# A change to a kernel

A Trainium2 kernel in Tile for eight cores. Each change is traced through the code before it is run; then its result is given, and at the end why.

## The inputs

From the reference program:

~~~python
D_MODEL = 2048
BATCH = 1
SEQ = 256
DEPTH = 2
N_A_LAYERS = (DEPTH + 1) // 2
N_B_LAYERS = DEPTH - N_A_LAYERS
RET_HEADS = 8
RET_DK = D_MODEL // RET_HEADS
RET_DV = 2 * RET_DK
RET_VDIM = RET_HEADS * RET_DV
RET_CHUNK = 128
ROPE_BASE = 10000.0
GN_EPS = 1e-5
ATT_HEADS = 16
ATT_DH = D_MODEL // ATT_HEADS
MOBA_BLOCK = 256
MOBA_TOPK = 3
MOBA_QCHUNK = 16
REL_BUCKETS = 32
REL_MAX_DIST = 1024
D_FF = 4 * D_MODEL
PLE_DIM = 256
RMS_EPS = 1e-6
NEG_INF = -1e30
kernel_name = "yoco_retention_moba_hybrid"
_drawn_inputs = setup_float32
def setup_float32(seed: int = 0) -> dict:
    key = jax.random.key(0)
    ks = jax.random.split(key, 20)
    f32 = jnp.float32
    def normal(k, shape, fan_in):
        return jax.random.normal(k, shape, f32) * (fan_in ** -0.5)
    def gain(k, shape):
        return 1.0 + 0.02 * jax.random.normal(k, shape, f32)
    ret_cols = 2 * D_MODEL + 2 * RET_VDIM
    return {
        "x": jax.random.normal(ks[0], (BATCH, SEQ, D_MODEL), f32),
        "p": jax.random.normal(ks[1], (DEPTH, BATCH, SEQ, PLE_DIM), f32),
        "ret_norm_g": gain(ks[2], (N_A_LAYERS, D_MODEL)),
        "ret_w_in": normal(ks[3], (N_A_LAYERS, D_MODEL, ret_cols), D_MODEL),
        "ret_w_out": normal(ks[4], (N_A_LAYERS, RET_VDIM, D_MODEL), RET_VDIM),
        "kv_norm_g": gain(ks[5], (D_MODEL,)),
        "w_kv": normal(ks[6], (D_MODEL, 2 * D_MODEL), D_MODEL),
        "att_norm_g": gain(ks[7], (N_B_LAYERS, D_MODEL)),
        "att_w_q": normal(ks[8], (N_B_LAYERS, D_MODEL, D_MODEL), D_MODEL),
        "att_w_o": normal(ks[9], (N_B_LAYERS, D_MODEL, D_MODEL), D_MODEL),
        "rel_bias": 0.5 * jax.random.normal(ks[10], (REL_BUCKETS, ATT_HEADS), f32),
        "mlp_norm_g": gain(ks[11], (DEPTH, D_MODEL)),
        "mlp_w_up": normal(ks[12], (DEPTH, D_MODEL, D_FF), D_MODEL),
        "mlp_w_down": normal(ks[13], (DEPTH, D_FF, D_MODEL), D_FF),
        "ple_norm_g": gain(ks[14], (DEPTH, D_MODEL)),
        "ple_w_up": normal(ks[15], (DEPTH, PLE_DIM, D_MODEL), PLE_DIM),
        "ple_w_gate": normal(ks[16], (DEPTH, D_MODEL, D_MODEL), D_MODEL),
        "final_norm_g": gain(ks[17], (D_MODEL,)),
    }
def setup_float32(seed=0):
    import zlib
    import numpy as np
    out = dict(_drawn_inputs(seed))
    spreads = {}
    factors = {'kv_norm_g': 8.0,
     'att_norm_g': 8.0,
     'mlp_norm_g': 2.77,
     'ple_norm_g': 42.32,
     'final_norm_g': 8.08}
    for name, (base, spread) in spreads.items():
        noise = np.random.default_rng([zlib.crc32(name.encode()), seed]).standard_normal(out[name].shape)
        drawn = base * np.exp(spread * noise) if base else spread * noise
        out[name] = __import__('jax').numpy.asarray(drawn.astype(out[name].dtype))
    for name, factor in factors.items():
        out[name] = (out[name] * factor).astype(out[name].dtype)
    return out
def setup_inputs():
    return {k: jnp.asarray(v).astype(jnp.bfloat16) for k, v in setup_float32(0).items()}
~~~

## The kernel

This version passes the check below. Parts that the changes do not touch are left out, as marked.

~~~python
import heapq
import math
import numpy as np
import ml_dtypes
import concourse.bass as bass
from concourse import mybir
A8 = ("core_a", "core_b", "hbm")
BF = mybir.dt.bfloat16
F32 = mybir.dt.float32
FH = mybir.dt.float16
U32 = mybir.dt.uint32
I32 = mybir.dt.int32
ACT = mybir.ActivationFunctionType
OP = mybir.AluOpType
AX = mybir.AxisListType
G = [list(range(8))]
ET = mybir.EngineType
def input_shard_spec():
    return {
        "ret_w_out": (None, A8, None),
        "att_w_q": (None, None, A8),
        "att_w_o": (None, None, A8),
# ... lines 23 to 31 left out
    half = 128
# ... lines 33 to 55 left out
def kernel(tc, ins, outs):
    nc = tc.nc
    out = outs[0]
    V, S, T, PL, SY = nc.vector, nc.scalar, nc.tensor, nc.gpsimd, nc.sync
# ... lines 60 to 64 left out
    wscr = nc.dram_tensor("t5_scratch", [2, 384], BF)
    pid = SY.partition_id()
    clk = [0.0]
# ... lines 68 to 77 left out
    ):
        def mm_tile(name):
            return pp.tile([128, 512], F32, name=name, tag="mm")
        def sm_tile(shape, dt, name):
            return pq.tile(shape, dt, name=name, tag="sm")
        ts, tt, stt = V.tensor_scalar, V.tensor_tensor, V.scalar_tensor_tensor
        def defer(ns, fn):
            seq[0] += 1
            heapq.heappush(pend, (clk[0] + ns, seq[0], fn))
        def run_due():
            while pend and pend[0][0] <= clk[0]:
                heapq.heappop(pend)[2]()
        def pm(out_, lhsT, rhs, **kw):
            T.matmul(out_, lhsT, rhs, **kw)
            clk[0] += 0.514 * int(np.prod(rhs.shape[1:]))
        def ptr(out_, in_, eye_):
            T.transpose(out_, in_, eye_)
            clk[0] += 66
        def mm(out_, lhsT, rhs, **kw):
            run_due()
            pm(out_, lhsT, rhs, **kw)
        def idle_to(t):
            n = int((t - clk[0]) * 0.75 / 131)
            if n >= 3:
                ps = mm_tile("idle")
                for _ in range(n):
                    T.matmul(ps[:, 0:256], warm[:, 0:128], warm[:], start=True, stop=True)
            clk[0] = max(clk[0], t)
        def until(flag):
            while not flag():
                due, _, fn = heapq.heappop(pend)
                idle_to(due)
                fn()
# ... lines 111 to 113 left out
        def need(ev):
            until(lambda: ev.ready is not None)
            while pend and pend[0][0] <= ev.ready:
                due, _, fn = heapq.heappop(pend)
                idle_to(due)
                fn()
            idle_to(ev.ready)
            return ev.tile
# ... lines 122 to 124 left out
        def wdma(out_, in_):
# ... lines 126 to 133 left out
            if gate_dep:
                tc.add_manual_dep(
# ... lines 136 to 140 left out
            if dep is not None:
                tc.add_manual_dep(
# ... lines 143 to 148 left out
        warm = cp.tile([128, 256], BF, name="warm")
        V.memset(warm[:], 0.0)
        eye = cp.tile([128, 128], BF, name="eye")
        SY.dma_start(out=eye[:], in_=eye_d[:, :])
        graw = cp.tile([64, 128], BF, name="graw")
        xt = ap_.tile([128, 2, 2048], BF, name="xt", tag="xt")
        x3 = ins["x"][0].rearrange("(h p) d -> p h d", p=128)
        win = ins["ret_w_in"][0].rearrange("(k p) n -> p k n", p=128)
        wqk = wp.tile([128, 16, 512], BF, name="wqk", tag="W0")
        wv = wp.tile([128, 16, 512], BF, name="wv", tag="W1")
        wg = wp.tile([128, 16, 512], BF, name="wg", tag="W2")
# ... lines 160 to 162 left out
        trig = cp.tile([128, 512], FH, name="trig")
        dec = cp.tile([128, 256], FH, name="dec")
# ... lines 165 to 180 left out
        xs = ap_.tile([128, 2, 256], BF, name="xs")
        SY.dma_start(out=xs[:], in_=x3[:, :, bass.ds(pid * 256, 256)])
        b16 = cp.tile([128, 514], BF, name="b16")
        J, oneh, one1 = b16[:, 0:128], b16[0:32, 128:512], b16[:, 512:513]
        rel = cp.tile([32, 2], BF, name="rel")
        pin = ap_.tile([128, 4, 256], BF, name="pin")
        pup = cp.tile([128, 4, 256], BF, name="pup")
        gfin = cp.tile([128, 256], BF, name="gfin")
        def load_small():
            SY.dma_start(out=b16[:], in_=b16_d[:, :])
            SY.dma_start(out=rel[:], in_=ins["rel_bias"][:, :])
            SY.dma_start(out=graw[16:32, :], in_=ins["kv_norm_g"].rearrange("(k p) -> k p", p=128))
            SY.dma_start(out=graw[32:48, :], in_=ins["att_norm_g"][0].rearrange("(k p) -> k p", p=128))
            SY.dma_start(out=graw[48:52, :], in_=ins["mlp_norm_g"].rearrange("l (k p) -> (l k) p", p=128))
            SY.dma_start(out=graw[52:56, :], in_=ins["ple_norm_g"].rearrange("l (k p) -> (l k) p", p=128))
        def load(dst, src, nk, cols, kstep=2, cstep=256):
            for c0 in range(0, cols, cstep):
                for k0 in range(0, nk, kstep):
                    wdma(dst[:, k0 : k0 + kstep, c0 : c0 + cstep], src[:, k0 : k0 + kstep, c0 : c0 + cstep])
        def kpn(a):
            return a.rearrange("(k p) n -> p k n", p=128)
        ups, dns, gates = [], [], []
        def load_up(layer, tags):
            src = kpn(ins["mlp_w_up"][layer])
            for i in range(2):
                t = wp.tile([128, 16, 512], BF, name=f"up{layer}{i}", tag=tags[i])
                load(t, src[:, :, 512 * i : 512 * i + 512], 16, 512)
                ups.append(t)
        def load_dn0(tags):
            src = ins["mlp_w_down"][0].rearrange("(r k p) n -> p (r k) n", p=128, k=8)
            for i in range(2):
                t = wp.tile([128, 8, 1024], BF, name=f"dn0{i}", tag=tags[i])
                for c in range(0, 1024, 256):
                    for k in (0, 4):
                        wdma(t[:, k : k + 4, c : c + 256], src[:, bass.ds(pid * 8 + k, 4), 1024 * i + c : 1024 * i + c + 256])
                dns.append(t)
        def load_dn1(tags):
            src = ins["mlp_w_down"][1].rearrange("(r g m p) n -> g p r m n", r=8, g=2, p=128)
            for g in range(2):
                t = wp.tile([128, 32, 256], BF, name=f"dn1{g}", tag=tags[g])
                for r in range(8):
                    wdma(t[:, 4 * r : 4 * r + 4, :], src[g, :, r, :, bass.ds(pid * 256, 256)])
                dns.append(t)
        def load_gate(layer):
            t = wp.tile([128, 16, 256], BF, name=f"gate{layer}", tag=["G0", "W2"][layer])
            load(t, kpn(ins["ple_w_gate"][layer]), 16, 256)
            gates.append(t)
        wo = wp.tile([128, 4, 2048], BF, name="wo", tag="W3")
        load_small()
        load(wo, kpn(ins["ret_w_out"][0]), 4, 2048)
        def load_p(l):
            sl = slice(2 * l, 2 * l + 2)
            SY.dma_start(out=pin[:, sl, :], in_=ins["p"][l, 0].rearrange("(h p) d -> p h d", p=128))
            SY.dma_start(out=pup[:, sl, :], in_=ins["ple_w_up"][l].rearrange("(k p) n -> p k n", p=128))
        load_p(0)
        load_up(0, ["U0", "U1"])
        def rsqrt(x, nm, between=()):
            between = list(between)
            def other():
                if between:
                    between.pop(0)()
            n = x.shape[1]
            y = kp.tile([128, n], F32, name="ry" + nm, tag=f"ry{n}", bufs=8)
            a = kp.tile([128, n], F32, name="ra" + nm, tag=f"ra{n}", bufs=4)
            cols = [slice(i, i + 1) for i in range(n)]
            ts(y[:].bitcast(I32), x.bitcast(I32), -0.5, float(0x5F3759DF), OP.mult, OP.add)
            other()
            for c in (3.0, 12.0):
                for i in cols:
                    stt(a[:, i], y[:, i], x[:, i], y[:, i], OP.mult, OP.mult)
                other()
                for i in cols:
                    stt(y[:, i], a[:, i], c, y[:, i], OP.subtract, OP.mult)
                if c == 3.0:
                    other()
            while between:
                other()
            return y
        def mean_sq(ev, nm, scale, eps):
            ms = kp.tile([128, 1], F32, name="ms" + nm, tag="ms", bufs=4)
            ev, c = (ev[1], 64) if isinstance(ev, tuple) else (ev, 128)
            n = ev.shape[2] - c
            mj = kp.tile([128, 8, n], F32, name="mj" + nm, tag=f"mj{n}", bufs=4)
            ts(mj[:], ev[:, :, c : c + n], scale, eps, OP.mult, OP.add, accum_out=ms[:])
            return ms
        def scaled_rsqrt(ev, nm, half):
            return rsqrt(mean_sq(ev, nm, cA[:, half : half + 1], cB[:, half : half + 1])[:], nm)
        block = []
        def close_block():
            if block:
                block.pop()[0].__exit__(None, None, None)
        def open_block(dests):
            close_block()
            cm = tc.collective(replica_groups=G, shared_outs=[d for _, d in dests], sems=len(dests), stream=f"s{len(opened) % 2}")
            opened.append(1)
            cc = cm.__enter__()
            block.append((cm, cc, {n: (sem, d) for sem, (n, d) in zip(cc.sems, dests)}))
        opened = []
        def exchange(ev, name, src, lat, **pattern):
            _, cc, dests = block[0]
            recv, dst = dests.pop(name)
            inc = cc.remote_dma_broadcast_einops(dst, src, remote_sem=recv, **(pattern or dict(repeat="R p f -> S p R f")))
            cc.wait_inc(recv, inc, acquire=[dst], **(dict(acquire_for_writing=[src]) if pattern else {}))
            ev.trigger = cc.last_trigger
            ev.tile = dst
            ev.ready = clk[0] + lat
        def ev_dest(name, half, n=129):
            return name, kp.tile([128, 8, n], F32, name=name, tag=f"ev{half}", bufs=2)[:]
        def ev_split(name, half):
            t = kp.tile([128, 8, 129], F32, name=name, tag=f"ev{half}", bufs=2)[:].rearrange("p r f -> p (r f)")
            return [(name + "ab"[i], t[:, a:b].rearrange("p (r f) -> p r f", r=8)) for i, (a, b) in enumerate(((0, 512), (512, 1032)))]
        def big(name, tag, shape=(2, 8, 256), dt=FH):
            return ap_.tile([128, *shape], dt, name=name, tag=tag)
        class Send:
            def __init__(self, h, half, nm, dt, gcol, tscale, split=False):
                self.split = split
                self.h, self.half, self.nm, self.dt, self.gcol, self.tscale = h, half, nm, dt, gcol, tscale
                self.pay = kp.tile([128, 129], F32, name="pay" + nm, tag=f"pay{half}")
                self.first = Ev()
                self.sq = kp.tile([128, 2, 128], BF, name="sq" + nm, tag="sq", bufs=3)
            def part(self, m):
                o = self.pay[:].bitcast(self.dt)[:, m * 128 : m * 128 + 128]
                S.activation(self.sq[:, m, :], self.h[:, m, :], ACT.Square)
                if self.gcol is None:
                    tt(o, self.h[:, m, :], self.tscale, OP.mult)
                else:
                    stt(o, self.h[:, m, :], gT[:, self.gcol + m : self.gcol + m + 1], self.tscale, OP.mult, OP.mult)
                if self.split and m == 0:
                    exchange(self.first, "ev" + self.nm + "a", self.pay[:, 0:64], 3300)
            def go(self, delay, after=None):
                ev = Ev()
                def fin():
                    ss = sm_tile([128, 1], F32, "ss" + self.nm)
                    for m in range(2):
                        pm(ss[:], self.sq[:, m, :], one1, start=(m == 0), stop=(m == 1))
                    S.copy(self.pay[:, 128:129], ss[:])
                    if self.split:
                        exchange(ev, "ev" + self.nm + "b", self.pay[:, 64:129], 2200)
                        ev.tile = (self.first.tile, ev.tile)
                    else:
                        exchange(ev, "ev" + self.nm, self.pay[:], 3300)
                    if after is not None:
                        after()
                defer(delay, fin)
                return ev
        def bcast(s, nm, keep=False):
            dt = F32 if keep else FH
            dg = kp.tile([128, 128], dt, name="dg" + nm, tag="dgf" if keep else "dg", bufs=2)
            ts(dg[:], eyef if keep else eyeh[:], s, None, OP.mult)
            sb = cp.tile([128, 128], F32, name="sb" + nm) if keep else kp.tile([128, 128], F32, name="sb" + nm, tag="sb", bufs=6)
            def fin():
                pb = sm_tile([128, 128], F32, "pb" + nm)
                pm(pb[:], ones[:] if keep else onesh[:], dg[:], start=True, stop=True)
                S.copy(sb[:], pb[:])
            return sb, fin
        def rhs_of(ev, k):
            if isinstance(ev, tuple):
                return ev[k % 2].bitcast(FH)[:, k // 2, 0:128]
            return ev.bitcast(FH)[:, k // 2, (k % 2) * 128 : (k % 2) * 128 + 128]
# ... lines 340 to 342 left out
        gT = cp.tile([128, 64], F32, name="gT")
# ... lines 344 to 346 left out
        eyef32 = cp.tile([128, 128], F32, name="eyef32")
        V.tensor_copy(eyef32[:], eye[:])
        eyef = eyef32[:]
        ones = cp.tile([128, 128], F32, name="ones")
        V.memset(ones[:], 1.0)
        eyeh = cp.tile([128, 128], FH, name="eyeh")
        V.tensor_copy(eyeh[:], eye[:])
        onesh = cp.tile([128, 128], FH, name="onesh")
        V.memset(onesh[:], 1.0)
        xT = ap_.tile([128, 16, 256], BF, name="xT", tag="xT")
        ssq4 = cp.tile([128, 2, 4], F32, name="ssq4")
        junk = ap_.tile([128, 2, 2048], BF, name="junk", tag="ub0")
        def x_transposes(c):
            tp = [sm_tile([128, 2, 256], BF, f"tp{c}{e}") for e in range(2)]
            for j in range(4):
                for h in range(2):
                    k = 4 * c + j
                    ptr(tp[j % 2][:, j // 2, h * 128 : h * 128 + 128], xt[:, h, k * 128 : k * 128 + 128], eye[:])
            for j in range(4):
                k = 4 * c + j
                if j % 2:
                    S.activation(xT[:, k, :], tp[1][:, j // 2, :], ACT.Copy, scale=gT[:, k : k + 1])
                else:
                    ts(xT[:, k, :], tp[0][:, j // 2, :], gT[:, k : k + 1], None, OP.mult)
        def x_squares(c):
            cs = slice(512 * c, 512 * c + 512)
            S.activation(junk[:, 0, cs], xt[:, 0, cs], ACT.Square, accum_out=ssq4[:, 0, c : c + 1])
            stt(junk[:, 1, cs], xt[:, 1, cs], 1.0, xt[:, 1, cs], OP.mult, OP.mult, accum_out=ssq4[:, 1, c : c + 1])
        qp = [mm_tile("qp"), mm_tile("kp")]
        ssq = cp.tile([128, 2], F32, name="ssq")
# ... lines 377 to 397 left out
        s0h = cp.tile([128, 2], F32, name="s0h")
        ts(s0h[:], s0[:], 0.5, None, OP.mult)
        s0v = cp.tile([128, 2], F32, name="s0v")
        ts(s0v[:], s0[:], 1.0 / 16, None, OP.mult)
        tt0 = cp.tile([128, 2], F32, name="tt0")
# ... lines 403 to 413 left out
        def rotary():
            rw = ap_.tile([128, 4, 2, 256], F32, name="rw", tag="ub1")
# ... lines 416 to 421 left out
            for i in range(2):
# ... lines 423 to 426 left out
                r = ap_.tile([128, 2, 256], FH, name=f"rot{i}", tag=f"rot{i}")
# ... lines 428 to 432 left out
        t2 = cp.tile([128, 2], F32, name="t2")
        tt(t2[:], tt0[:], tt0[:], OP.mult)
        cA = cp.tile([128, 2], F32, name="cA")
        cB = cp.tile([128, 2], F32, name="cB")
        cE = cp.tile([128, 2], F32, name="cE")
        cF = cp.tile([128, 2], F32, name="cF")
        ts(cE[:], t2[:], 1024.0 / 2048, None, OP.mult)
        ts(cF[:], t2[:], 1024e-6, None, OP.mult)
        cC = cp.tile([128, 2], F32, name="cC")
        cD = cp.tile([128, 2], F32, name="cD")
# ... lines 443 to 447 left out
        def scores0():
            qT, kT = rot
            scA, scB = mm_tile("scA"), mm_tile("scB")
            for c in range(2):
                pm(scA[:, 0:256], kT[:, c, 0:128], qT[:, c, :], start=(c == 0), stop=(c == 1))
            for c in range(2):
                pm(scB[:, 0:128], kT[:, c, 128:256], qT[:, c, 128:256], start=(c == 0), stop=(c == 1))
            sA = ap_.tile([128, 256], FH, name="sA")
            sB = ap_.tile([128, 128], FH, name="sB")
            tt(sA[:], scA[:, 0:256], dec[:], OP.mult)
            tt(sB[:], scB[:, 0:128], dec[:, 0:128], OP.mult)
            scored.extend([sA, sB])
# ... lines 460 to 463 left out
        vt = ap_.tile([128, 2, 512], FH, name="vt")
# ... lines 465 to 468 left out
        st2 = cp.tile([128, 2, 6], F32, name="st2")
        mv2 = cp.tile([128, 2, 2], F32, name="mv2")
        ve2 = cp.tile([128, 2], F32, name="ve2")
        nb2 = cp.tile([128, 2], F32, name="nb2")
# ... lines 473 to 488 left out
        def ret_yn(i):
            yns[i] = kp.tile([128, 512], FH, name=f"yn{i}", tag="k1", bufs=8)
            S.activation(yns[i][:], ys[i][:], ACT.Identity, scale=gn[0][:, i : i + 1], bias=nb2[:, i : i + 1])
        class RetGate:
            def __init__(self, h):
                self.h, self.turned = h, 0
                self.th = kp.tile([128, 512], FH, name=f"th{h}", tag="k1", bufs=8)
                self.yg = kp.tile([128, 512], FH, name=f"yg{h}", tag="k1", bufs=8)
                self.po = kp.tile([128, 512], FH, name=f"po{h}", tag="k1", bufs=8)
                self.nm = f"1{h}"
# ... lines 499 to 510 left out
                def turn():
                    tp = sm_tile([128, 256], FH, f"otp{h}{c}")
                    for i in range(2):
                        ptr(tp[:, i * 128 : i * 128 + 128], yg[:, 256 * c + i * 128 : 256 * c + i * 128 + 128], eyeh[:])
                    if c == 0:
                        S.copy(self.po[:, cs], tp[:])
                    else:
                        V.tensor_copy(self.po[:, cs], tp[:])
                    self.turned += 1
# ... lines 520 to 540 left out
            def total(self):
                rs, nm, half = need(self.rs), self.nm, self.h
                h = ap_.tile([128, 2, 128], F32, name="h" + nm, tag=f"h{half}", bufs=2)
# ... lines 544 to 566 left out
        G_KV, G_ATT, G_MLP, G_PLE = 16, 32, 48, 52
        xsT = ap_.tile([128, 2, 256], BF, name="xsT")
# ... lines 569 to 574 left out
        pT = ap_.tile([128, 2, 2, 256], BF, name="pT")
        def small_p(l):
            tpp = mm_tile(f"tpp{l}")[:].bitcast(BF).rearrange("p (c m t) -> p c m t", c=2, m=2)[:, 0]
            for h in range(2):
                for k in range(2):
                    ptr(tpp[:, k, h * 128 : h * 128 + 128], pin[:, 2 * l + h, k * 128 : k * 128 + 128], eye[:])
            S.copy(pT[:, l], tpp)
            pu = late[f"pu{l}"] = ap_.tile([128, 2, 256], FH, name=f"pu{l}")
            def fin():
                pp0 = mm_tile(f"pp{l}")
                for i in range(2):
                    sl = slice(i * 128, i * 128 + 128)
                    for k in range(2):
                        a, b = (pup[:, k, sl], pT[:, 0, k, :]) if l == 0 else (pT[:, 1, k, sl], pup[:, 2 + k, :])
                        pm(pp0[:, i * 256 : i * 256 + 256], a, b, start=(k == 0), stop=(k == 1))
                S.activation(pu[:].rearrange("p m t -> p (m t)"), pp0[:], ACT.Copy, scale=0.5)
            defer(1200 + 800 * l, fin)
# ... lines 592 to 594 left out
        wvec = cp.tile([2, 384], BF, name="wvec")
# ... lines 596 to 599 left out
        Tb = cp.tile([128, 2, 256], BF, name="Tb")
        SY.dma_start(out=Tb[:], in_=bass.AP(wscr, 0, [[1, 128], [384, 2], [1, 256]]))
        wkv = wp.tile([128, 16, 512], BF, name="wkv", tag="W2")
        wqo = wp.tile([128, 2, 16, 256], BF, name="wqo", tag="W3")
        kvsrc = kpn(ins["w_kv"])
        def load_kv(j):
            for k0 in range(0, 16, 4):
                wdma(wkv[:, k0 : k0 + 4, 256 * j : 256 * j + 256], kvsrc[:, k0 : k0 + 4, bass.ds(pid * 256 + 2048 * j, 256)])
# ... lines 608 to 611 left out
        def load_rest():
            limit[0] = 5
            load_p(1)
            load(wqo[:, 1, 0:4], wosrc[:, 0:4], 4, 256)
        wosrc = kpn(ins["att_w_o"][0])
        def load_more(after):
            gate_dep.append(after)
            load(wqo[:, 1, 4:16], wosrc[:, 4:16], 12, 256)
            load_up(1, ["U0", "U1"])
        def load_last(after):
            limit[0] = 6
            gate_dep.append(after)
            load_dn1(["W0", "W1"])
            load_gate(1)
            SY.dma_start(out=gfin[:], in_=bass.AP(ins["final_norm_g"], 0, [[0, 128], [1, 256]]))
        def out_proj(og_ev, w, nk, per, resid, half, nm, gcol, after=None):
            og = need(og_ev)
            pss = [mm_tile(f"op{m}" + nm) for m in range(2)]
            h = ap_.tile([128, 2, 128], F32, name="h" + nm, tag=f"h{half}", bufs=2)
# ... lines 631 to 645 left out
        def mlp_scale(et, half, nm):
            ms = mean_sq(et, "m" + nm, cC[:, half : half + 1], cD[:, half : half + 1])
            V.reciprocal(ms[:], ms[:])
            sb, fin = bcast(ms[:], "m" + nm)
            def done():
                fin()
                scales[nm] = sb
            defer(2000, done)
        def mlp_up(ev, up, half, g, nm, gather):
            et = need(ev)
            if g == 0:
                mlp_scale(et, half, nm)
            r = kp.tile([128, 512], FH, name=f"r{g}" + nm, tag="k1", bufs=8)
            u = kp.tile([128, 512], FH, name=f"u{g}" + nm, tag="k1", bufs=8)
            todo = []
            for m2 in range(2):
# ... lines 662 to 671 left out
                sl = slice(m2 * 256, m2 * 256 + 256)
                S.activation(r[:, sl], ps[:, 0:256], ACT.Relu, scale=1.0 / 16)
                if not gather:
                    tt(u[:, sl], r[:, sl], r[:, sl], OP.mult)
                    continue
                todo.append(sl)
                if m2:
                    until(lambda: nm in scales)
                if nm in scales:
                    for sl in todo:
                        tt(u[:, sl], r[:, sl], r[:, sl], OP.mult)
                        u3, sb = u[:, sl].rearrange("p (m t) -> p m t", m=2), scales[nm]
                        tt(u3, u3, sb[:].unsqueeze(1).to_broadcast([128, 2, 128]), OP.mult)
                    todo = []
            if not gather:
                return u
            ua = Ev()
            def send():
                exchange(ua, f"ua{g}" + nm, u[:], 4500)
# ... lines 691 to 694 left out
        class Down:
            def __init__(self, layer, half, hprev):
                nm = self.nm = f"2{layer}{half}"
                self.layer, self.half, self.hprev = layer, half, hprev
                self.t = None if layer else kp.tile([128, 2, 128], F32, name="t" + nm, tag="k1", bufs=8)
                self.h = ap_.tile([128, 2, 128], F32, name="h" + nm, tag=f"h{half}", bufs=2)
                self.snd = Send(self.h, half, nm, FH, G_PLE + 2 * layer, tb[half][:], split=bool(layer and half))
            def tail(self, ps, m):
                stt(self.h[:, m, :], ps[:, 0:128], 256.0, self.hprev[:, m, :], OP.mult, OP.add)
                self.snd.part(m)
                if m == 1:
                    return self.h, self.snd.go(800)
# ... lines 707 to 719 left out
            def partial(self, us, dn, hooks={}):
                part = parts[self.half][:, 0]
                for g in range(8):
# ... lines 723 to 735 left out
                    if g % 2 == 0:
                        self.copied = V.tensor_copy(part[:, g, :], ps[:, 0:256])
                    else:
                        S.copy(part[:, g, :], ps[:, 0:256])
                if 8 in hooks:
                    hooks[8]()
                self.rs = Ev()
                exchange(self.rs, "rs" + self.nm, part, 3200, rearrange="R p S f -> S p R f")
            def total(self):
                rs, gate = need(self.rs), Gate0(self.half, self.h)
                pss = [mm_tile(f"sum{m}" + self.nm) for m in range(2)]
                for m in range(2):
                    for r in range(8):
                        mm(pss[m][:, 0:128], eyeh[:], rs[:, r, m * 128 : m * 128 + 128], start=(r == 0), stop=(r == 7))
                for m in range(2):
                    stt(self.t[:, m, :], pss[m][:, 0:128], 256.0, scales["a" + "AB"[self.half]][:], OP.mult, OP.mult)
                for m in range(2):
                    tt(self.h[:, m, :], self.t[:, m, :], self.hprev[:, m, :], OP.add)
                for m in range(2):
                    self.snd.part(m)
                gate.ev = self.snd.go(1150, gate.arriving)
                return gate
        class Gate0:
            def __init__(self, half, hprev):
                self.half, self.hprev, self.nm = half, hprev, f"g0{half}"
                self.ev, self.done, self.auto = None, False, True
            def arriving(self):
                nm, half = self.nm, self.half
                self.pu = late["pu0"][:, :, half * 128 : half * 128 + 128]
                self.hp = kp.tile([128, 2, 128], F32, name="hp" + nm, tag="k1", bufs=8)
                tt(self.hp[:], self.hprev[:], self.pu, OP.add)
                if self.auto:
                    defer(self.ev.ready + 100 - clk[0], self.scale)
            def scale(self):
                nm = self.nm
                s = scaled_rsqrt(self.ev.tile, nm, self.half)
                self.sb, fin0 = bcast(s[:], nm)
                def fin():
                    fin0()
                    self.done = True
                defer(2450 + max(0, self.ev.ready - clk[0]), fin)
            def products(self):
                nm = self.nm
                et = need(self.ev)
                pss = [mm_tile(f"z{m}" + nm) for m in range(2)]
                z = kp.tile([128, 2, 128], F32, name="z" + nm, tag="k1", bufs=8)
                self.th = kp.tile([128, 2, 128], FH, name="th" + nm, tag="k1", bufs=8)
                todo = []
                for m in range(2):
                    for k in range(16):
                        mm(pss[m][:, 0:128], gates[0][:, k, m * 128 : m * 128 + 128], rhs_of(et, k), start=(k == 0), stop=(k == 15))
                    todo.append(m)
                    if m:
                        until(lambda: self.done)
                    if self.done:
                        for i in todo:
                            tt(z[:, i, :], pss[i][:, 0:128], self.sb[:], OP.mult)
                        for i in todo:
                            S.activation(self.th[:, i, :], z[:, i, :], ACT.Tanh, scale=0.5)
                        todo = []
            def rest(self, after=None):
                nm, half = self.nm, self.half
                h = ap_.tile([128, 2, 128], F32, name="h" + nm, tag=f"h{half}", bufs=2)
                snd = Send(h, half, "3" + nm, FH, None, tb[half][:])
                t = kp.tile([128, 2, 128], FH, name="t" + nm, tag="k1", bufs=8)
                for m in range(2):
                    tt(t[:, m, :], self.th[:, m, :], self.pu[:, m, :], OP.mult)
                for m in range(2):
                    tt(h[:, m, :], t[:, m, :], self.hp[:, m, :], OP.add)
                for m in range(2):
                    snd.part(m)
                return h, snd.go(1600 if half == 0 else 1750, after)
        kTa = ap_.tile([128, 2, 256], FH, name="kTa", tag="rot0")
        va = ap_.tile([128, 2, 256], FH, name="va", tag="rot1")
        wkvh, wqh = wkv[:].bitcast(FH), wqo[:].bitcast(FH)[:, 0]
        def fold(dst, src, c, k, act):
            g = gT[:, c + k : c + k + 1]
            if act:
                S.activation(dst, src, ACT.Copy, scale=g)
            else:
                ts(dst, src, g, None, OP.mult)
        def fold_q(k, t):
            defer(t, lambda: fold(wqh[:, k, :], wqo[:, 0, k, :], G_ATT, k, k % 3 == 2))
        def fold_early():
            for k in range(16):
                defer(5300 + 150 * k, lambda k=k: fold(wkvh[:, k, 0:256], wkv[:, k, 0:256], G_KV, k, k % 2 == 1))
            for k in range(8):
                fold_q(k, 9100 + 200 * k)
        def fold_late():
            for k in range(8, 16):
                fold_q(k, 100 + 220 * (k - 8))
            for k in range(16):
                defer(2000 + 220 * k, lambda k=k: fold(wkvh[:, k, 256:512], wkv[:, k, 256:512], G_KV, k, k % 2 == 1))
        class Attn:
            def __init__(self, ev, half):
                self.half, self.nm, self.nb = half, f"at{half}", half + 1
                self.et = need(ev)
                self.s = scaled_rsqrt(self.et, self.nm, half)
                self.sb, fin = bcast(self.s[:], self.nm)
                defer(1900, fin)
                self.ao = Ev()
                self.v_at = self.held = None
            def k(self):
                half, nm = self.half, self.nm
                ps = mm_tile("k" + nm)
                for m in range(2):
                    for k in range(16):
                        mm(ps[:, m * 128 : m * 128 + 128], wkvh[:, k, m * 128 : m * 128 + 128], rhs_of(self.et, k), start=(k == 0), stop=(k == 15))
                run_due()
                tt(kTa[:, :, half * 128 : half * 128 + 128], ps[:, 0:256].rearrange("p (m t) -> p m t", m=2), self.sb[:].unsqueeze(1).to_broadcast([128, 2, 128]), OP.mult)
            def q(self, after=None):
                nm, nk = self.nm, 128 * self.nb
                q = kp.tile([128, 2, 128], FH, name="q" + nm, tag="qT")
                for m in range(2):
                    ps = mm_tile(f"q{m}" + nm)
                    for k in range(16):
                        mm(ps[:, 0:128], wqh[:, k, m * 128 : m * 128 + 128], rhs_of(self.et, k), start=(k == 0), stop=(k == 15))
                    stt(q[:, m, :], ps[:, 0:128], 128.0 ** -0.5, self.sb[:], OP.mult, OP.mult)
                def scores():
                    sc = mm_tile("sc" + nm)
                    for hd in range(2):
                        o = sc[:, hd * 256 : hd * 256 + nk]
                        pm(o, q[:, hd, :], kTa[:, hd, 0:nk], start=True, stop=False)
                        pm(o, J, Tb[:, hd, 256 - nk : 256], start=False, stop=True)
                    scv = sc[:].rearrange("p (c t) -> p c t", c=2)[:, :, 0:nk]
                    mx = kp.tile([128, 2], F32, name="mx" + nm, tag="mx")
                    V.tensor_reduce(mx[:], scv, AX.X, OP.max, negate=True)
                    sm = kp.tile([128, 2], F32, name="sm" + nm, tag="smx")
                    P = kp.tile([128, 2, 256], FH, name="P" + nm, tag="k1", bufs=8)
                    dg = kp.tile([128, 2, 128], FH, name="dgP" + nm, tag="dgP")
                    for hd in range(2):
                        S.activation(P[:, hd, 0:nk], scv[:, hd, :], ACT.Exp, bias=mx[:, hd : hd + 1], accum_out=sm[:, hd : hd + 1])
                    def norm():
                        V.reciprocal(sm[:], sm[:])
                        for hd in range(2):
                            ts(dg[:, hd, :], eyeh[:], sm[:, hd : hd + 1], None, OP.mult)
                        if after is not None:
                            after()
                    defer(1300, norm)
                    defer(2100, lambda: self.probs(P, dg))
                defer(450, scores)
            def v(self):
                nm = self.nm
                ps = mm_tile("v" + nm)
                for k in range(16):
                    mm(ps[:, 0:256], rhs_of(self.et, k), wkvh[:, k, 256:512], start=(k == 0), stop=(k == 15))
                S.activation(va[:, self.half, :], ps[:, 0:256], ACT.Copy, scale=self.s[:])
                self.v_at = clk[0] + 450
                if self.held is not None:
                    defer(450, lambda: self.out(self.held))
            def probs(self, P, dg):
                nm, nb = self.nm, self.nb
                tp = mm_tile("ptp" + nm)
                for hd in range(2):
                    for b in range(nb):
                        c = (hd * nb + b) * 128
                        pm(tp[:, c : c + 128], P[:, hd, b * 128 : b * 128 + 128], dg[:, hd, :], start=True, stop=True)
                PT = kp.tile([128, 4, 128], FH, name="PT" + nm, tag="k1", bufs=8)
                S.copy(PT[:, 0 : 2 * nb, :].rearrange("p c t -> p (c t)"), tp[:, 0 : 2 * nb * 128])
                defer(450 + 150 * nb, lambda: self.out(PT))
            def out(self, PT):
                if self.v_at is None:
                    self.held = PT
                    return
                nm, nb, half = self.nm, self.nb, self.half
                o = mm_tile("pv" + nm)
                for hd in range(2):
                    for b in range(nb):
                        pm(o[:, hd * 128 : hd * 128 + 128], va[:, b, hd * 128 : hd * 128 + 128], PT[:, hd * nb + b, :], start=(b == 0), stop=(b == nb - 1))
                pa = kp.tile([128, 256], FH, name="pa" + nm, tag="pa")
                S.copy(pa[:], o[:, 0:256])
                exchange(self.ao, "ao" + nm, pa[:], 3200)
                if half:
                    open_block([ev_dest("ev41", 1)] + [(f"ua{g}bA", big(f"ua{g}bA", f"ub{g}", (8, 512))[:]) for g in range(2)])
        class Gate1:
            def __init__(self, ev, h5, half):
                self.ev, self.h5, self.half, self.nm, self.fe = ev, h5, half, f"g1{half}", Ev()
                self.pu = late["pu1"][:, half, :]
                self.cols = [slice(0, 160), slice(160, 256)]
                self.pss = [None, None]
            def turn(self):
                self.htp = mm_tile("htp" + self.nm)
                for m in range(2):
                    ptr(self.htp[:, m * 128 : m * 128 + 128], self.h5[:, m, :], eyef)
                self.hp = kp.tile([128, 256], F32, name="hp" + self.nm, tag="k1", bufs=8)
            def residual(self):
                tt(self.hp[:], self.htp[:, 0:256], self.pu, OP.add)
            def scale(self, between=()):
                nm, half = self.nm, self.half
                self.et = et = need(self.ev)
                self.sh = rsqrt(mean_sq(et, nm, cE[:, half : half + 1], cF[:, half : half + 1])[:], nm, between)
            def prod(self, c, et, ks):
                if self.pss[c] is None:
                    self.pss[c] = mm_tile(f"z{c}" + self.nm)
                cs = self.cols[c]
                for k in ks:
                    mm(self.pss[c][:, 0 : cs.stop - cs.start], rhs_of(et, k), gates[1][:, k, cs], start=(k == 0), stop=(k == 15))
            def early(self, first):
                et = (need(first), None)
                for c in range(2):
                    self.prod(c, et, range(0, 16, 2))
            def products(self, ks=range(16)):
                nm, half, pu = self.nm, self.half, self.pu
                z = kp.tile([128, 256], FH, name="z" + nm, tag="k1", bufs=8)
                t = kp.tile([128, 256], FH, name="t" + nm, tag="k1", bufs=8)
                h6 = self.h6 = kp.tile([128, 256], F32, name="h6" + nm, tag="k1", bufs=8)
                self.pay = pay = kp.tile([128, 130], F32, name="fpay" + nm, tag=f"pay{half}")
                steps = []
                for c, cs in enumerate(self.cols):
                    self.prod(c, self.et, ks)
                    S.activation(z[:, cs], self.pss[c][:, 0 : cs.stop - cs.start], ACT.Tanh, scale=self.sh[:])
                    steps.append(
                        [
                            lambda cs=cs: tt(t[:, cs], z[:, cs], pu[:, cs], OP.mult),
                            lambda cs=cs: tt(h6[:, cs], t[:, cs], self.hp[:, cs], OP.add),
                            lambda cs=cs: stt(pay[:].bitcast(FH)[:, cs], h6[:, cs], tt0[:, half : half + 1], gfin[:, cs], OP.mult, OP.mult),
                        ]
                    )
                return steps
            def squares(self):
                jk = kp.tile([128, 256], BF, name="jk" + self.nm, tag="jk")
                for c, cs in enumerate(self.cols):
                    S.activation(jk[:, cs], self.h6[:, cs], ACT.Square, accum_out=self.pay[:, 128 + c : 129 + c])
            def send(self, i):
                exchange(self.fe, f"fev{self.nm}{i}", self.pay[:, [slice(0, 80), slice(80, 130)][i]], 4500)
                self.fe.tile = self.whole
            def dest(self):
                name, self.whole = ev_dest("fev" + self.nm, self.half, 130)
                return [(name + "0", self.whole[:, :, 0:80]), (name + "1", self.whole[:, :, 80:130])]
        def finish(ev, half, other=None):
            nm = f"fin{half}"
            et = need(ev)
            if half:
                x = mean_sq(et, nm, cA[:, 1:2], cB[:, 1:2])
                s = kp.tile([128, 1], F32, name="s" + nm, tag="sfin")
                S.activation(s[:], x[:], ACT.Sqrt, scale=1.0 / 256)
                other()
                V.reciprocal(s[:], s[:])
            else:
                s = scaled_rsqrt(et, nm, half)
            o = ap_.tile([128, 8, 256], BF, name="o" + nm, tag=f"ub{half}")
            src = et.bitcast(FH)
            def store(eng, a, b):
                eng.dma_start(
                    out=out[0, half * 128 : half * 128 + 128, 256 * a : 256 * b],
                    in_=o[:, a:b, :].rearrange("p r f -> p (r f)"),
                )
            def rest():
                ts(o[:, 2:6, :], src[:, 2:6, 0:256], s[:], None, OP.mult)
                store(SY, 2, 6)
            ts(o[:, 0:2, :], src[:, 0:2, 0:256], s[:], None, OP.mult)
            S.activation(o[:, 6:8, :], src[:, 6:8, 0:256], ACT.Copy, scale=s[:])
            store(SY, 0, 2)
            store(S, 6, 8)
# ... lines 990 to 994 left out
        retB.partial()
        defer(4200, retB.total)
        up, dn = ups[0:2], dns[0:2]
        usA = [mlp_up(e1A, up, 0, 0, "aA", False)]
        usA.append(mlp_up(e1A, up, 0, 1, "aA", False))
        h1B, e1B = retB.out
        usB = [mlp_up(e1B, up, 1, 0, "aB", False)]
        parts = [big(f"parts{h}", f"ub{h}") for h in range(2)]
        aod, evx = big("aod", "xT"), ap_.tile([128, 2, 8, 129], F32, name="evx", tag="xt")
# ... lines 1004 to 1020 left out
        def sum_a():
            r["g"] = dA.total()
        def gate_a():
            r["h3"], r["e3"] = r["g"].rest(fold_late)
        defer(3300, sum_a)
        fold_early()
        usB.append(mlp_up(e1B, up, 1, 1, "aB", False))
        load_rest()
        dB.partial(usB, dn, {3: lambda: r["g"].products(), 4: gate_a})
        load_more(dB.copied)
        h3A, e3A = r["h3"], r["e3"]
        def sum_b():
            r["gB"] = dB.total()
            r["gB"].auto = False
        defer(3300, sum_b)
        aA = Attn(e3A, 0)
        aA.k()
        until(lambda: "gB" in r)
        gB = r["gB"]
        aA.q(gB.scale)
        aA.v()
        gB.products()
        small_p(1)
        h3B, e3B = gB.rest()
        h4A, e4A = out_proj(aA.ao, wqo[:, 1], 16, 2, h3A, 0, "40", G_MLP + 2)
        aB = Attn(e3B, 1)
        load_last(e3B.trigger)
# ... lines 1048 to 1053 left out
        h4B, e4B = out_proj(aB.ao, wqo[:, 1], 16, 2, h3B, 1, "41", G_MLP + 2, later)
        uaA.append(mlp_up(e4A, up, 0, 1, "bA", True))
        open_block(
            [
# ... lines 1058 to 1062 left out
        )
        uaB.append(mlp_up(e4B, up, 1, 0, "bB", True))
        uaB.append(mlp_up(e4B, up, 1, 1, "bB", True))
        d = Down(1, 0, h4A)
        d.gathered(uaA, dn, 0)
# ... lines 1068 to 1072 left out
        gA.residual()
        gA.scale()
        h5B, e5B = d.gathered(uaB, dn, 1)
        gB = Gate1(e5B, h5B, 1)
        first, second = gA.products()
        for f in first:
            f()
        until(lambda: e5B.ready is not None)
        open_block(gA.dest() + gB.dest())
        gA.send(0)
        gB.turn()
        gB.early(d.snd.first)
        gB.scale(second)
        gB.residual()
        gA.squares()
        gA.send(1)
        for pair in zip(*gB.products(range(1, 16, 2))):
            for f in pair:
                f()
        gB.squares()
        root = kp.tile([128, 1], F32, name="root", tag="sfin")
        S.activation(root[:], ones[:, 0:1], ACT.Sqrt)
        gB.send(0)
        gB.send(1)
        close_block()
        rest = finish(gA.fe, 0)
        finish(gB.fe, 1, rest)
        until(lambda: not pend)
~~~

## The check

Each version is built for the chip and then run in the instruction-level simulator with its race detector on. The run must end, and the outputs must be finite and agree with the reference within bounds. A version can fail by a data race, a semaphore race, a deadlock, NaN or inf, wrong values, a read of memory that it has not written, or a refusal by the build. The simulator fills memory that was never written with NaN and refuses most reads of bytes that still belong to an earlier tile. Tile gives a tile its slot at its first write; tiles of one tag take their slots in the order in which the code first writes them, while other ready work may be reordered; a deadlock over slots is found when the kernel is built.

## Change 1, to the kernel above

~~~diff
--- before.py
+++ after.py
@@ -766,14 +766,14 @@
                 tt(self.hp[:], self.hprev[:], self.pu, OP.add)
                 if self.auto:
                     defer(self.ev.ready + 100 - clk[0], self.scale)
-            def scale(self):
-                nm = self.nm
-                s = scaled_rsqrt(self.ev.tile, nm, self.half)
+            def scale(self, between=(), lat=2450):
+                nm, half = self.nm, self.half
+                s = rsqrt(mean_sq(self.ev.tile, nm, cA[:, half : half + 1], cB[:, half : half + 1])[:], nm, between)
                 self.sb, fin0 = bcast(s[:], nm)
                 def fin():
                     fin0()
                     self.done = True
-                defer(2450 + max(0, self.ev.ready - clk[0]), fin)
+                defer(lat + max(0, self.ev.ready - clk[0]), fin)
             def products(self):
                 nm = self.nm
                 et = need(self.ev)
@@ -834,7 +834,7 @@
                 self.sb, fin = bcast(self.s[:], self.nm)
                 defer(1900, fin)
                 self.ao = Ev()
-                self.v_at = self.held = None
+                self.v_at = self.held = self.spread = None
             def k(self):
                 half, nm = self.half, self.nm
                 ps = mm_tile("k" + nm)
@@ -863,16 +863,26 @@
                     sm = kp.tile([128, 2], F32, name="sm" + nm, tag="smx")
                     P = kp.tile([128, 2, 256], FH, name="P" + nm, tag="k1", bufs=8)
                     dg = kp.tile([128, 2, 128], FH, name="dgP" + nm, tag="dgP")
+                    self.rb = kp.tile([128, 256], F32, name="rb" + nm, tag="rb")
                     for hd in range(2):
                         S.activation(P[:, hd, 0:nk], scv[:, hd, :], ACT.Exp, bias=mx[:, hd : hd + 1], accum_out=sm[:, hd : hd + 1])
-                    def norm():
-                        V.reciprocal(sm[:], sm[:])
-                        for hd in range(2):
-                            ts(dg[:, hd, :], eyeh[:], sm[:, hd : hd + 1], None, OP.mult)
-                        if after is not None:
-                            after()
-                    defer(1300, norm)
-                    defer(2100, lambda: self.probs(P, dg))
+                    norm = [lambda: V.reciprocal(sm[:], sm[:])]
+                    norm += [lambda hd=hd: ts(dg[:, hd, :], eyeh[:], sm[:, hd : hd + 1], None, OP.mult) for hd in range(2)]
+                    def spread():
+                        ps = sm_tile([128, 256], F32, "rbp" + nm)
+                        pm(ps[:], onesh[:], dg[:].rearrange("p c t -> p (c t)"), start=True, stop=True)
+                        S.copy(self.rb[:], ps[:])
+                        self.spread = True
+                    def late_norm():
+                        for f in norm:
+                            f()
+                        defer(600, spread)
+                    if after is not None:
+                        after([lambda: None] + norm)
+                        defer(2200, spread)
+                    else:
+                        defer(1300, late_norm)
+                    defer(1500, lambda: self.probs(P))
                 defer(450, scores)
             def v(self):
                 nm = self.nm
@@ -883,13 +893,13 @@
                 self.v_at = clk[0] + 450
                 if self.held is not None:
                     defer(450, lambda: self.out(self.held))
-            def probs(self, P, dg):
+            def probs(self, P):
                 nm, nb = self.nm, self.nb
                 tp = mm_tile("ptp" + nm)
                 for hd in range(2):
                     for b in range(nb):
                         c = (hd * nb + b) * 128
-                        pm(tp[:, c : c + 128], P[:, hd, b * 128 : b * 128 + 128], dg[:, hd, :], start=True, stop=True)
+                        pm(tp[:, c : c + 128], P[:, hd, b * 128 : b * 128 + 128], eyeh[:], start=True, stop=True)
                 PT = kp.tile([128, 4, 128], FH, name="PT" + nm, tag="k1", bufs=8)
                 S.copy(PT[:, 0 : 2 * nb, :].rearrange("p c t -> p (c t)"), tp[:, 0 : 2 * nb * 128])
                 defer(450 + 150 * nb, lambda: self.out(PT))
@@ -897,13 +907,14 @@
                 if self.v_at is None:
                     self.held = PT
                     return
+                until(lambda: self.spread)
                 nm, nb, half = self.nm, self.nb, self.half
                 o = mm_tile("pv" + nm)
                 for hd in range(2):
                     for b in range(nb):
                         pm(o[:, hd * 128 : hd * 128 + 128], va[:, b, hd * 128 : hd * 128 + 128], PT[:, hd * nb + b, :], start=(b == 0), stop=(b == nb - 1))
                 pa = kp.tile([128, 256], FH, name="pa" + nm, tag="pa")
-                S.copy(pa[:], o[:, 0:256])
+                tt(pa[:], o[:, 0:256], self.rb[:], OP.mult)
                 exchange(self.ao, "ao" + nm, pa[:], 3200)
                 if half:
                     open_block([ev_dest("ev41", 1)] + [(f"ua{g}bA", big(f"ua{g}bA", f"ub{g}", (8, 512))[:]) for g in range(2)])
@@ -1037,7 +1048,7 @@
         aA.k()
         until(lambda: "gB" in r)
         gB = r["gB"]
-        aA.q(gB.scale)
+        aA.q(lambda steps: gB.scale(steps, 1900))
         aA.v()
         gB.products()
         small_p(1)
~~~

### Trace

1. The diff, hunk by hunk.
 - `Gate0.scale` gains `between` and `lat`; `scaled_rsqrt` is inlined as `rsqrt(mean_sq(...), nm, between)`.
 - `Attn.__init__` adds `self.spread = None`.
 - `scores` adds `self.rb` ([128, 256] F32, pool `kp`, tag `rb`). It splits `norm` into three closures, adds `spread` (one tile of PSUM tag `sm`, 1 KiB per partition) and `late_norm`, and passes the closures to `after`. The probs delay goes from 2100 to 1500.
 - `probs` drops `dg` and multiplies by `eyeh`.
 - `out` gains `until(lambda: self.spread)` and evacuates with `tt(pa, o, rb)` on VectorE in place of `S.copy`.
 - The call becomes `aA.q(lambda steps: gB.scale(steps, 1900))`.

2. Is the inlined `scale` the same number? `scaled_rsqrt(ev, nm, half)` is `rsqrt(mean_sq(ev, nm, cA[:, half : half + 1], cB[:, half : half + 1])[:], nm)`, the same expression with an empty `between`. Gate A's deferred call keeps `lat=2450`, so it is unchanged.

3. Are all the closures in `between` run, and when? The list is `[None-lambda, reciprocal, ts hd0, ts hd1]`.
 - In `rsqrt` with n = 1, the first `other()` after the bit trick takes the None entry.
 - At c = 3.0, after the `a` product comes the reciprocal, and after the `y` product comes ts hd0.
 - At c = 12.0, after the `a` product comes ts hd1. `while between` then finds nothing.
 The reciprocal precedes both `ts`. All three are written synchronously inside `scores`, before `defer(2200, spread)` is registered, so `dg` has its writer before `spread` reads it. `hd=hd` binds each index.

4. Does `gB.scale` now run before `gB.ev` has a tile? It moves from scores+1300 into `scores` itself. `dB.total` ends with `self.snd.go(1150, gate.arriving)`, which defers the exchange to T+1150. `until(lambda: "gB" in r)` puts `aA.q` no earlier than T. `q` runs 32 products of 128 columns, 32 × 0.514 × 128 = 2105 ns, and then `defer(450, scores)`, due at T+2555 or later. The heap pops by due time, so `fin` at T+1150 comes first. `fin` uses `pm` only, so nothing nests in it. `exchange` sets `ev.tile` and `ev.ready` (about T+4450), and `arriving` follows with `auto` False. `self.ev.ready - clk[0]` is therefore a number.

5. The data may not have landed at T+2555. `mean_sq` reads `ev.tile` after `cc.wait_inc(recv, inc, acquire=[dst])` was traced, so VectorE must wait for arrival rather than read early. Can that wait form a cycle, since the reciprocal and `dg` now stand behind it? The matching sends on every core need `part`, the `ss` product and `S.copy(self.pay[:, 128:129])`. All were written before `scores`, and none reads `dg`, `rb` or `PT`. Every core runs this program, so the arrival never depends on the blocked work. The move costs time, not progress.

6. Algebra of the new normalisation.
 - `probs`: lhsT `P[:, hd, block]` is [query, key] and rhs `eyeh` is [query, query'], giving key × query of the raw exponentials. TensorE computes `lhsT.T @ rhs`, as the Trainium skill's TensorE page states.
 - `out`: lhsT `va[:, b, ...]` is [key, dim] and rhs `PT` is [key, query], so `o` is dim × query, with head hd in columns hd·128 to hd·128+127.
 - `spread`: lhsT `onesh`, rhs `dg` as [128, 256]. Column hd·128+t sums one nonzero, 1/sum of query t in head hd, and every partition receives it.
 The product `o * rb` divides each query column of each head by its own sum. The layouts agree, and the weight enters exactly once because `dg` left `probs`.

7. Range. `bias=mx` is the negated maximum, so P is at most 1 and the sum lies in [1, 256]. The fp16 reciprocal is at least 1/256, as before. `PT` in fp16 copies fp16 values through an fp32 bank, and `o` stays fp32 until scaled. `pa` holds the same quantity as earlier, so no overflow appears.

8. Columns at half 0: nb = 1, nk = 128. `probs` writes tp columns 0 to 255, and PT slots 0 and 1 are filled and read. At half 1, nb = 2: c runs 0, 128, 256, 384, and all four slots are filled. `rb` is written over all 256 columns in both halves, and both halves of `dg` are written. No unwritten byte reaches `tt`.

9. Operand rules. `tt(pa[:], o[:, 0:256], self.rb[:], OP.mult)` has one PSUM input and one SBUF input; the Trainium skill's PSUM page allows VectorE one tensor input from PSUM. The output is fp16 in SBUF. `spread` is fp16 × fp16 into fp32, 256 columns, inside one 2 KiB bank, with start and stop set. `S.copy` from PSUM to fp32 SBUF is legal.

10. Can `until(lambda: self.spread)` run out of entries or pass too soon? For A, `spread` is in the heap from `scores`. For B, given no `after`, `late_norm` is due at 1300 and then `spread` at about 1900. `probs` is due at 1500 and `out` at 1500 + 450 + 300 = 2250, so `spread` is already done. For A, `out` is due near 2100 and `spread` at 2200; one pop or a few reach it. If `v_at` is None, the method returns first and `v` re-defers it. The wait precedes `mm_tile("pv")`, so no new PSUM tile is held across nested work. The flag is set after `S.copy(self.rb[:], ps[:])` is traced, so `rb` has a writer.

11. B's `q` call sits in left-out lines 1048-1053; an `after` taking no argument there would break, but nothing printed shows one.

12. Slots. `rb` of A is last read in A's `out`. `out_proj(aA.ao...)` needs that exchange before `aB` exists, so B's `rb` write follows. `dgP`'s last reader is now `spread`, also before `out`. The `k1` order around here is hp, P, PT, z, th, t against eight slots. P's release moves earlier, and PT's reader waits only for `spread`, which takes no `k1` tile. The `sm` tile of `spread` is freed by the next ScalarE copy. No cycle closes.

13. Block order. B's `out` now comes about 600 ns earlier, hence so does `open_block([ev_dest("ev41", 1)] + ...)`. `ao` is exchanged before it. `ev40`'s deferred send precedes B's `k` and `q`, thousands of nanoseconds earlier. The full destination lists are left out. Opening sooner only helps the later `ua` sends.

14. `pa` is now written by VectorE. `exchange` takes it as its source after the write, so the send depends on the new writer. Reuse by B under tag `pa` is a tracked tile access whichever engine writes. `o` changes reader engine only, and its tile dependency orders it after the products.

15. SBUF growth is 1 KiB per `rb` buffer; the total cannot be formed from the printed lines.

16. Weighing: no fault was followed to a failure. The riskiest new access is the early read of `self.ev.tile` in `gB.scale`. The order 1150 before 2105 + 450, together with `cc.wait_inc(recv, inc, acquire=[dst]...)`, closes it. The residue is the unseen B call and block contents. The forecast is that the version passes.

Verdict before the run: it passes the check (chance of passing: 84 in 100).

### Result

The version passed the check.

## Why change 1 passed

A near version read memory that it had not written, or went out of bounds:

~~~text
concourse.bass_interp.WorkerFailure: Worker process crashed during simulation: 1 (exit code 1), 3 (exit code 1), 8 (exit code 1)
Worker 1 raised RuntimeError: Attempt to read data for sbuf tensor rbat0_1912 (id: 153) accessed memory that's uninitialized
(The other workers' errors are in this exception's `raised`, and on stderr.)
~~~

From that version to this one:

~~~diff
--- before.py
+++ after.py
@@ -835,5 +835,5 @@
                 defer(1900, fin)
                 self.ao = Ev()
-                self.v_at = self.held = None
+                self.v_at = self.held = self.spread = None
             def k(self):
                 half, nm = self.half, self.nm
@@ -873,4 +873,5 @@
                         pm(ps[:], onesh[:], dg[:].rearrange("p c t -> p (c t)"), start=True, stop=True)
                         S.copy(self.rb[:], ps[:])
+                        self.spread = True
                     def late_norm():
                         for f in norm:
@@ -878,6 +879,6 @@
                         defer(600, spread)
                     if after is not None:
-                        after([lambda: None] * 2 + norm)
-                        defer(2600, spread)
+                        after([lambda: None] + norm)
+                        defer(2200, spread)
                     else:
                         defer(1300, late_norm)
@@ -907,4 +908,5 @@
                     self.held = PT
                     return
+                until(lambda: self.spread)
                 nm, nb, half = self.nm, self.nb, self.half
                 o = mm_tile("pv" + nm)
~~~

The easiest place to break is `tt(pa[:], o[:, 0:256], self.rb[:], OP.mult)`. `rb` is written only by `S.copy(self.rb[:], ps[:])` inside `spread`, which sits in the heap and is traced when popped. By the code, a read traced before that write has no writer to depend on, so Tile does not make it wait for that write.

For half 0 the delays of the near version are out of order. `probs` is due 1500 after `scores`, its two products advance `clk` by 2 × 0.514 × 128 = 132, and `out` follows 450 + 150 after them, at about 2232 if `probs` is popped when due. `spread` is due at 2200 here and was due at 2600 in the near version. At 2200 it comes some 30 ahead of `out`, so by the printed delays that move alone would already put the write first (not run); the `until` makes the order independent of so small a margin.

The near version had no `until(lambda: self.spread)`. Its message names the tensor, `rbat0`, as uninitialized: half 0's `rb`, read in `out` before `spread` had written it. The message does not name the instruction; the `tt` is the only printed reader.

In the passing version `self.spread` starts as None, and becomes True only after the `S.copy` is traced. `until` pops the heap until then, so the write always precedes the read in trace order and Tile makes VectorE wait for it. Half 1 was safe by its delays too: `spread` at about 1900, `out` at about 1500 + 263 + 750 = 2513, with four products in `probs`.

The trace in hindsight. The forecast was right. Step 10 decided it, with the `until` and with the flag set after the `S.copy`. Its times for `out` are false: it left out the products that `probs` itself runs before it defers `out`. A's `out` is due at about 2232, not near 2100, so after `spread` at 2200, and B's at about 2513, not 2250. The error was harmless, since the `until` holds for either order. Step 16 named the early read of `self.ev.tile` as the riskiest access; the near run shows that the read of `rb` was, and step 10 had already covered it. Step 13 rested on left-out code for `ev40` and the block's destinations, step 11 on the unseen call of B, and step 15 on a space total that cannot be formed. The pass settles those doubts for this build and simulator run, and nothing about the chip.

To carry over. When a change moves a tile's write into a deferred callback, compare its due time with the reader's, and check that a flag set after the traced write is awaited before the read; Tile orders a read only after a write already traced.
